# A change to a kernel

A Trainium2 kernel in raw Bass. Each change is traced through the code before it is run; then its result is given, and at the end why.

## The inputs

From the reference program:

~~~python
D_MODEL = 1024
BATCH = 1
SEQ = 1024
DEPTH = 2
GRID_W = 64
CTX_LEN = 256
N_MIXERS = 3
HEAD_DIM = 64
ROT_FREQS = HEAD_DIM // 4
ROPE_THETA = 10000.0
Q_BLOCK = 128
DIFF_HEADS = D_MODEL // (2 * HEAD_DIM)
DIFF_V_DIM = 2 * HEAD_DIM
SWA_Q_HEADS = D_MODEL // HEAD_DIM
SWA_KV_HEADS = 4
SWA_GROUP = SWA_Q_HEADS // SWA_KV_HEADS
WINDOW = 128
FOURIER_GROUPS = 4
FOURIER_GROUP_DIM = D_MODEL // FOURIER_GROUPS
N_GROUPS = 4
EXPERTS_PER_GROUP = 8
N_EXPERTS = N_GROUPS * EXPERTS_PER_GROUP
TOP_K = 2
D_EXPERT = 512
MOE_BLOCK = 128
EPS = 1e-6
NEG_INF = -1e30
kernel_name = 'hybrid_diffusion_trunk_diffattn_swa_fnet_hmoe'
_drawn_inputs = setup_inputs
def setup_inputs(seed: int = 0) -> dict:
    key = jax.random.key(seed)
    ks = iter(jax.random.split(key, 40))
    def nrm(shape, scale):
        return scale * jax.random.normal(next(ks), shape, jnp.float32)
    d = D_MODEL
    n_a = len(range(0, DEPTH, N_MIXERS))
    n_b = len(range(1, DEPTH, N_MIXERS))
    n_f = len(range(2, DEPTH, N_MIXERS))
    return {
        'x': nrm((BATCH, SEQ, d), 1.0),
        'c': nrm((BATCH, d), 1.0),
        'ctx': nrm((BATCH, CTX_LEN, d), 1.0),
        'c_ctx': nrm((d,), 1.0),
        'ada_w': nrm((DEPTH, d, 6 * d), 0.5 * d ** -0.5),
        'ada_b': nrm((DEPTH, 6 * d), 0.02),
        'norm1_g': 1.0 + nrm((DEPTH, d), 0.05),
        'norm2_g': 1.0 + nrm((DEPTH, d), 0.05),
        'a_wqkv': nrm((n_a, d, 3 * DIFF_HEADS * 2 * HEAD_DIM), d ** -0.5),
        'a_wo': nrm((n_a, DIFF_HEADS * DIFF_V_DIM, d), (DIFF_HEADS * DIFF_V_DIM) ** -0.5),
        'a_q_norm': 1.0 + nrm((n_a, HEAD_DIM), 0.05),
        'a_k_norm': 1.0 + nrm((n_a, HEAD_DIM), 0.05),
        'a_lambda_q1': nrm((n_a, HEAD_DIM), 0.1),
        'a_lambda_k1': nrm((n_a, HEAD_DIM), 0.1),
        'a_lambda_q2': nrm((n_a, HEAD_DIM), 0.1),
        'a_lambda_k2': nrm((n_a, HEAD_DIM), 0.1),
        'a_subln_g': 1.0 + nrm((n_a, DIFF_V_DIM), 0.05),
        'b_wqkv': nrm((n_b, d, (SWA_Q_HEADS + 2 * SWA_KV_HEADS) * HEAD_DIM), d ** -0.5),
        'b_wo': nrm((n_b, SWA_Q_HEADS * HEAD_DIM, d), (SWA_Q_HEADS * HEAD_DIM) ** -0.5),
        'b_q_norm': 1.0 + nrm((n_b, HEAD_DIM), 0.05),
        'b_k_norm': 1.0 + nrm((n_b, HEAD_DIM), 0.05),
        'b_sink': nrm((n_b, SWA_Q_HEADS), 0.5),
        'f_wo': nrm((n_f, d, d), d ** -0.5),
        'r_w1': nrm((DEPTH, d, N_GROUPS), d ** -0.5),
        'r_b1': nrm((DEPTH, N_GROUPS), 0.01),
        'r_w2': nrm((DEPTH, N_GROUPS, d, EXPERTS_PER_GROUP), d ** -0.5),
        'r_b2': nrm((DEPTH, N_GROUPS, EXPERTS_PER_GROUP), 0.01),
        'e_w13': nrm((DEPTH, N_EXPERTS, d, 2 * D_EXPERT), d ** -0.5),
        'e_w2': nrm((DEPTH, N_EXPERTS, D_EXPERT, d), D_EXPERT ** -0.5),
    }
def setup_inputs(seed=0):
    import zlib
    import numpy as np
    out = dict(_drawn_inputs(seed))
    spreads = {}
    factors = {'norm1_g': 4.963,
     'a_q_norm': 8.0,
     'a_k_norm': 8.0,
     'a_lambda_q1': 4.972,
     'a_lambda_q2': 8.0,
     'a_lambda_k2': 4.891,
     'a_subln_g': 3.336,
     'b_q_norm': 8.0,
     'b_k_norm': 8.0,
     'b_sink': 8.0,
     'r_b1': 8.0,
     'r_b2': 8.0}
    for name, (base, spread) in spreads.items():
        noise = np.random.default_rng([zlib.crc32(name.encode()), seed]).standard_normal(out[name].shape)
        drawn = base * np.exp(spread * noise) if base else spread * noise
        out[name] = __import__('jax').numpy.asarray(drawn.astype(out[name].dtype))
    for name, factor in factors.items():
        out[name] = (out[name] * factor).astype(out[name].dtype)
    return out
~~~

## The kernel

This version passes the check below. Parts that the changes do not touch are left out, as marked.

~~~python
import math
import concourse.bass as bass
from concourse import mybir
F32 = mybir.dt.float32
BF16 = mybir.dt.bfloat16
F32R = mybir.dt.float32r
I32 = mybir.dt.int32
ALU = mybir.AluOpType
ACT = mybir.ActivationFunctionType
AX = mybir.AxisListType.X
P = 128
D = 1024
KD = D // P
SEQ, CTX = 1024, 256
TX, TC = SEQ // P, CTX // P
# ... lines 16 to 18 left out
HD = 64
# ... lines 20 to 23 left out
NE = NG * EPG
# ... lines 25 to 29 left out
FIXED = [[16], [0, 1, 2]]
# ... lines 31 to 44 left out
def row_plan(l):
    order, own = row_order(l)
    units, first, at = [], [0] * NE, 0
    for r in order:
        first[r] = GRAIN * at
# ... lines 50 to 56 left out
    first[own] = P * len(units)
    return units, first, own
UNITS, FIRST, OWN = zip(*(row_plan(l) for l in range(2)))
assert all([r for r, at, size in UNITS[l][0]] == list(range(NE - len(FIXED[l]), NE)) for l in range(2))
NU = [len(units) for units in UNITS]
NBT = max(NU) + 1 + NFB + 1
EMPTY = 1 << 20
TILES = [TA, TX]
# ... lines 65 to 70 left out
def build(nc, x, c, ctx, c_ctx, ada_w, ada_b, norm1_g, norm2_g, a_wqkv, a_wo, a_q_norm, a_k_norm,
# ... lines 72 to 119 left out
        def __init__(self, tag, at=None):
# ... lines 121 to 127 left out
    psum = nc.alloc_psum_tensor("psum", [P, 8, HALF], F32)
# ... lines 129 to 139 left out
    class Chain:
        def __init__(self, name):
            self.sem, self.base, self.n = sem(name), 0, 0
        def link(self, eng, ins):
            self.n += 1
            ins.then_inc(self.sem, 1)
            eng.wait_ge(self.sem, self.base + self.n)
# ... lines 147 to 156 left out
    dvec, poolc = Chain("s_dve_chain"), Chain("s_pool_chain")
# ... lines 158 to 198 left out
    A = Arena("qkv", Q.at)
# ... lines 200 to 210 left out
    A = Arena("ada", after_qkv)
# ... lines 212 to 216 left out
    A = Arena("prep1", after_qkv)
    vstg = A("vstg", [P, TA, 256])
    A = Arena("tail", arena0_at + 178304)
# ... lines 220 to 223 left out
    A = Arena("prep")
# ... lines 225 to 283 left out
    def load_x(sp, l, t):
# ... lines 285 to 289 left out
        else:
            src = ctx[0, (t - TX) * P:(t - TX + 1) * P, :] if t >= TX else x[0, t * P:(t + 1) * P, :]
            if t >= 2:
                sp.wait_ge(s_pxn, t - 1)
            sp.dma_start(pxt0[:, t % 2], src).then_inc(s_px[t % 2], 16)
# ... lines 295 to 297 left out
    def sp_ahead(sp, l):
        sp.wait_ge(s_fbtab, l + 1)
        if l == 0:
            for t in range(2):
                load_x(sp, 1, t)
            for s in range(2):
                sp.dma_start(pg2[:, s], mod_d[0, s:s + 1, 5 * D:].broadcast_to([P, D])).then_inc(s_pg, 16)
# ... lines 305 to 346 left out
        for par in range(2):
# ... lines 348 to 369 left out
    def pe_front(pe, l):
# ... lines 371 to 419 left out
        for u in units:
            s = u.n
            first = s == 0
# ... lines 423 to 473 left out
    def act_small_loads(act, step):
        if step == 0:
            act.dma_start(sinks[:, :], b_sink.broadcast_to([P, 16])).then_inc(s_small, 16)
            act.dma_start(subg[:, :], a_subln_g.rearrange("o e -> e o")).then_inc(s_small, 16)
            for l in range(2):
                act.dma_start(brt[:, l, 0:NG], r_b1[l:l + 1, :].broadcast_to([P, NG])).then_inc(s_small, 16)
                act.dma_start(brt[:, l, NG:], r_b2[l:l + 1].rearrange("o g e -> o (g e)").broadcast_to([P, NE])).then_inc(s_small, 16)
# ... lines 481 to 487 left out
    def act_first_loads(act):
# ... lines 489 to 491 left out
        for dst, src in vecs:
            act.dma_start(dst, src.broadcast_to([P, HD])).then_inc(s_adabias, 16)
        act.wait_ge(s_adazero, 1)
        for l in range(2):
            for j in range(4):
                act.dma_start(adab[32 * j:32 * j + 2, 3 * l:3 * l + 3], ada_b[l:l + 1, :].rearrange("o (p j n) -> j o p n", p=3, j=4)[j].broadcast_to([2, 3, HALF])).then_inc(s_adabias, 16)
# ... lines 498 to 501 left out
    def act_front(act, l):
        units = UNIT[l]
        def weigh(t):
# ... lines 505 to 509 left out
            nc.scalar.activation(pu[:, t % 2], py2[:, t % 2, 0], ACT.Copy, scale=wsel[:, 0, tile:tile + 1]).then_inc(s_py0, 1)
# ... lines 511 to 527 left out
        def evac(u):
# ... lines 529 to 533 left out
            nc.scalar.activation(qstg[:, u.par, 0, 0:nb], psum[:, 2 + u.par, 0:nb * P].rearrange("p (b n) -> p b n", b=nb), ACT.Copy).then_inc(s_qhi, 1)
# ... lines 535 to 541 left out
        def take(u):
            act.wait_ge(s_qacc, u.U + 1)
            if u.kind == "v":
                at = (u.chunk - 4) * HALF
                nc.scalar.activation(V[:, u.t, at:at + HALF], psum[:, u.par, :], ACT.Copy).then_inc(s_qaccfree, 1)
# ... lines 547 to 602 left out
    def act_value_pairs(act):
        for g, (a, b) in enumerate(PAIRS):
# ... lines 605 to 607 left out
            nc.scalar.activation(vp[:, 0], psum[:, 7 * g % 4, :], ACT.Copy).then_inc(s_vc, 1)
    def pool_rstd(pool, dst, src, half, ready, request):
        settled(pool, *request)
        poolc.link(pool, nc.gpsimd.tensor_scalar(src, src, EPS, None, ALU.add))
        nc.gpsimd.tensor_tensor(dst, src, half, ALU.pow).then_inc(ready, 1)
    def pool_front(pool, l):
# ... lines 614 to 616 left out
        def rotate(u):
# ... lines 618 to 622 left out
            src = qxn[:, par, 0:heads * HD].rearrange("p (h a b f) -> p h a b f", a=2, b=2, f=16)
# ... lines 624 to 683 left out
    def dve_front(dve, l):
# ... lines 685 to 710 left out
        def low(u):
            if u.heads:
                m = u.heads // 2 * P
                dve.wait_ge(s_qhi, u.R + 1)
                nc.vector.tensor_tensor(qstg[:, u.par, 1].rearrange("p b n -> p (b n)")[:, 0:m], psum[:, 2 + u.par, 0:m],
                                        qstg[:, u.par, 0].bitcast(F32).rearrange("p b n -> p (b n)")[:, 0:m], ALU.subtract).then_inc(s_qev, 1)
        def rotate(u):
# ... lines 718 to 722 left out
            nc.vector.tensor_tensor(xn3, psum[:, par, 0:n].rearrange("p (h d) -> p h d", d=HD),
                                    qrs[:, par, 0:heads].unsqueeze(2).broadcast_to([P, heads, HD]), ALU.mult).then_inc(s_qxn, 1)
# ... lines 725 to 781 left out
    def dve_value_pairs(dve):
        V_ = nc.vector
# ... lines 784 to 803 left out
        V_.tensor_tensor(B12, B12, B11, ALU.subtract).then_inc(s_vd, 1)
        sums(1)
        for g, (a, b) in enumerate(PAIRS):
# ... lines 807 to 815 left out
            V_.tensor_tensor(A12, A12, vS[:, g % 2, 1], ALU.subtract).then_inc(s_vd, 1)
# ... lines 817 to 833 left out
    def load_router_columns(sp, l):
        for s in range(2 - l):
            for n, src in enumerate([mod_d[l, s, 4 * D:5 * D], mod_d[l, s, 3 * D:4 * D], norm2_g[l]]):
                sp.dma_start(rcol[:, s, n], src.rearrange("(k p) -> p k", p=P), allow_slow_non_contiguous=True).then_inc(s_rcol, 16)
# ... lines 838 to 843 left out
    A = Arena("out", after_V)
    oT = A("oT", [P, KD, NTOK])
    oT1 = nc.alloc_sbuf_tensor_at("out_oT1", [P, KD, SEQ], F32, offset=A.at - 4 * KD * SEQ)
    A = Arena("att0", A.at)
    KQ_AT = A.at
# ... lines 849 to 852 left out
        A.at = KQ_AT + (n + 1) * 8 * D * 4
# ... lines 854 to 871 left out
    A = Arena("att1")
# ... lines 873 to 875 left out
    A = Arena("att1b", KQ_AT)
# ... lines 877 to 891 left out
    def load_head(sp, h, only=None):
# ... lines 893 to 909 left out
    def load_q(sp, t, half):
        src = qk_d[4 * half:4 * half + 4, :, :, t * P:(t + 1) * P]
        for rows in range(2):
            for m in range(2):
                sp.dma_start(aq1[64 * rows:64 * rows + 64, half, m].bitcast(F32).rearrange("d u x n -> d (u x) n"),
                             src[:, :, 64 * m:64 * m + 64, :].rearrange("u x d n -> d (u x) n")).then_inc(s_aq[half], 16)
# ... lines 916 to 920 left out
        for par in range(2):
# ... lines 922 to 1016 left out
    def act_att0(act):
# ... lines 1018 to 1038 left out
        for n, (h, t) in enumerate(UNITS0):
# ... lines 1040 to 1044 left out
            nc.scalar.activation(aT0[:, n % 2, 0:4, :], psum[:, 6, 0:4 * P].rearrange("p (b n) -> p b n", n=P), ACT.Copy).then_inc(s_took[0], 1)
# ... lines 1046 to 1102 left out
    def pe_att1(pe):
        NU = len(UNITS1)
# ... lines 1105 to 1159 left out
    def act_att1(act):
        NU = len(UNITS1)
# ... lines 1162 to 1176 left out
        for n, (t, j) in enumerate(UNITS1):
            act.wait_ge(s_turn[0], N0 + n + 1)
            nc.scalar.activation(aT1[:, n % 2, 0:4, :], psum[:, 6, :].rearrange("p (b n) -> p b n", n=P), ACT.Copy).then_inc(s_took[0], 1)
# ... lines 1180 to 1182 left out
            if total > 8:
                nc.scalar.activation(aT1[:, n % 2, 8:total, :], psum[:, 6, 0:(total - 8) * P].rearrange("p (b n) -> p b n", n=P), ACT.Copy).then_inc(s_took[2], 1)
# ... lines 1185 to 1187 left out
    def dve_att1(dve):
        NU = len(UNITS1)
        def peak(n, m):
            if n >= NU:
# ... lines 1192 to 1195 left out
            dvec.link(dve, nc.vector.reduce_max(mx[:, n % 2, m:m + 1], psum[:, 3 * m:3 * m + 3, :].rearrange("p b n -> p (b n)")[:, 0:width], AX, negate=True))
            nc.vector.tensor_tensor(nmax[:, n % 2, m:m + 1], mx[:, n % 2, m:m + 1], negsink[:, h:h + 1], ALU.min).then_inc(s_nmax, 1)
        def weigh(n):
            if n >= NU:
# ... lines 1200 to 1202 left out
            dvec.link(dve, nc.vector.tensor_tensor(rden[:, q], den[:, q], es[:, q], ALU.add))
# ... lines 1204 to 1232 left out
    s_pinfree, s_y, s_x1, s_x1ss, s_x1rs, s_h, s_h2 = [sem(n) for n in ("s_pinfree", "s_y", "s_x1", "s_x1ss", "s_x1rs", "s_h", "s_h2")]
    s_h2t, s_h2ta, s_h2td, s_rl, s_rld = [sem(n) for n in ("s_h2t", "s_h2ta", "s_h2td", "s_rl", "s_rld")]
    s_x1st = [sem("s_x1st0"), sem("s_x1st1")]
    s_h2st = [sem("s_h2st0"), sem("s_h2st1")]
# ... lines 1237 to 1243 stand in the diff
    x1 = A("x1", [P, 2, D])
    xsq = A("sq", [P, 2, D])
    hm = A("hm", [P, 2, D])
    h2 = A("h2", [P, 2, D])
    xt1 = nc.alloc_sbuf_tensor_at("post_xt1", [P, 2, D], F32, offset=KQ_AT + 2 * D * 4)
    assert A.at <= KQ_AT + 8 * D * 4
    R = Arena("route", arena0_at + 178304)
    chosen = R("chosen", [P, 2, TA, NE])
    both = R("both", [P, TA, NE])
# ... lines 1253 to 1257 left out
    parts_ = R("parts", [P, 3, TA])
# ... lines 1259 to 1266 left out
    A = Arena("postc", KQ_AT + 16 * D * 4)
    h2T = A("h2T", [P, 2, KD, P])
    xss = A("ss", [P, 2])
    xrs = A("rs", [P, 2])
    bc1 = A("bc1", [P, 1, 4, D])
    wrs = A("wrs", [P, 2, KD, NG + NE])
# ... lines 1273 to 1279 stand in the diff
    fixany = R("fixany", [P, 2, NE])
    headrow = R("headrow", [P, 2, 3])
    headval = R("headval", [P, 2, TA, 2], BF16)
    def sp_post(sp, l):
        def step(t, par):
            T = TA * l + t
            if l:
                src = xs_d[ds(t * P, P), :]
            else:
                src = ctx[0, (t - TX) * P:(t - TX + 1) * P, :] if isinstance(t, int) and t >= TX else x[0, ds(t * P, P), :]
            sp.wait_ge(s_pinfree, T + 1)
            sp.dma_start(XT[l][:, par], src).then_inc(s_pin[par], 16)
# ... lines 1292 to 1304 stand in the diff
        def turn(T, par):
            pe.wait_ge(s_x1, T + 3)
            pe.wait_ge(s_h2ta, T + 1)
            pe.wait_ge(s_h2td, T + 1)
            for k in range(KD):
                ins = nc.tensor.transpose(psum[:, 4 + k // 4, (k % 4) * P:(k % 4 + 1) * P], x1[:, par, k * P:(k + 1) * P], ident)
# ... lines 1311 to 1351 left out
    def dve_pick(dve, l, t):
        V_ = nc.vector
        L = lambda ins: dvec.link(dve, ins)
# ... lines 1355 to 1369 left out
        V_.tensor_tensor(edist[:, t:t + 1], tops[:, 2:3], tops[:, 1:2], ALU.subtract)
# ... lines 1371 to 1373 left out
    def dve_fixed(dve, l):
        far, first, count = 1e6, float(FIXED[l][0]), float(len(FIXED[l]))
        for number, place in ((iota[:, 0:NE], fixrow[:, :]), (col(0), fixcol[:, :])):
            w = place.shape[1]
            nc.vector.tensor_scalar(fixany[:, 0, 0:w], number, first, None, ALU.is_ge)
            dvec.link(dve, nc.vector.tensor_scalar(fixany[:, 1, 0:w], number, first + count, None, ALU.is_lt))
            dvec.link(dve, nc.vector.tensor_tensor(fixany[:, 0, 0:w], fixany[:, 0, 0:w], fixany[:, 1, 0:w], ALU.mult))
            dvec.link(dve, nc.vector.tensor_scalar(fixany[:, 1, 0:w], number, far, far, ALU.mult, ALU.add))
            dvec.link(dve, nc.vector.tensor_tensor(fixany[:, 0, 0:w], fixany[:, 0, 0:w], fixany[:, 1, 0:w], ALU.mult))
            dvec.link(dve, nc.vector.tensor_tensor(place, fixany[:, 0, 0:w], number, ALU.add))
        for n, r in enumerate(range(NE - len(FIXED[l]), NE)):
            nc.vector.memset(headrow[:, 0, n:n + 1], float(GRAIN * ROOM[l][r]))
            nc.vector.memset(headrow[:, 1, n:n + 1], float(FIRST[l][r] + 1))
        for q in range(2):
            nc.vector.tensor_copy(headval[:, q, :, 0], col(1 + q).broadcast_to([P, TA]))
            ins = nc.vector.tensor_copy(headval[:, q, :, 1], cst[:, C_TOK:C_TOK + TA])
        dvec.link(dve, ins)
    def dve_post(dve, l):
        for n in range(2):
            nc.vector.tensor_copy(rowmap[:, n], col(3 + 2 * l + n).broadcast_to([P, P]))
        nc.vector.tensor_copy(expmap[:, :], col(0).broadcast_to([P, P]))
        dvec.link(dve, nc.vector.memset(pre[:, 0], 0.0))
# ... lines 1396 to 1400 left out
        def router_weights(s):
            col_of = lambda n: rcol[:, s, n].unsqueeze(2).broadcast_to([P, KD, NG + NE])
            dve.wait_ge(s_rcol, 96 + 48 * l)
            dvec.link(dve, nc.vector.scalar_tensor_tensor(rcol[:, s, 0], rcol[:, s, 0], 1.0, rcol[:, s, 2], ALU.add, ALU.mult))
            nc.vector.tensor_tensor(wrs[:, s], wrt[:, l], col_of(0), ALU.mult)
            dvec.link(dve, nc.vector.tensor_tensor(wsh[:, s], wrt[:, l], col_of(1), ALU.mult))
# ... lines 1407 to 1410 left out
        def upper(T, par):
            dve.wait_ge(s_h2t, T + 1)
# ... lines 1413 to 1423 stand in the diff
            nc.vector.scalar_tensor_tensor(logits[:, t, :], psum[:, 6 + par, 0:NG + NE], xrs[:, par:par + 1], rbias[:, s], ALU.mult, ALU.add).then_inc(s_rld, 1)
            dve.wait_ge(s_rld, T + 3)
        def step(t, par):
            T = TA * l + t
            s = int(t >= TX)
# ... lines 1429 to 1440 stand in the diff
            upper(T, par)
            if begin:
                dve.wait_ge(s_bcd, 1 + s + 2 * l)
            last = t == TILES[l] - 1
# ... lines 1445 to 1448 left out
            if last:
                ins.then_inc(s_rtp, 1)
            else:
                dvec.link(dve, ins)
# ... lines 1453 to 1457 left out
    def act_post(act, l):
        if l == 0:
            for s in s_x1st + s_h2st:
                act.sem_inc(s, 16)
            act.sem_inc(s_h2ta, 1)
        def lower(t, par):
            T = TA * l + t
            act.wait_ge(s_h2t, T + 1)
            nc.scalar.activation(h2T[:, par, 0:4, :], psum[:, 4, :].rearrange("p (b n) -> p b n", b=4), ACT.Copy).then_inc(s_h2ta, 1)
            act.wait_ge(s_h2, T + 1)
            act.dma_start(h2_d[ds(t * P, P), :], h2[:, par]).then_inc(s_h2st[par], 16)
        def step(t, par):
            T = TA * l + t
            act.wait_ge(s_x1, T + 3)
            if l:
                act.wait_ge(s_h2, T - 1)
            nc.scalar.activation((hm if l else xsq)[:, par], x1[:, par], ACT.Square, scale=1 / 32, accum_out=xss[:, par:par + 1]).then_inc(s_x1ss, 1)
            act.dma_start(xs_d[ds(t * P, P), :], x1[:, par]).then_inc(s_x1st[par], 16)
            lower(t, par)
        tile_steps(act, TILES[l], step)
    def pool_post(pool, l):
        def step(t, par):
            T = TA * l + t
            pool_rstd(pool, xrs[:, par:par + 1], xss[:, par:par + 1], neghalf[:, 0:1], s_x1rs, (s_x1ss, T + 1))
        tile_steps(pool, TILES[l], step, poolc, 1)
# ... lines 1483 to 1489 stand in the diff
    xg = M("xg", [P, 2, D])
    xT = M("xT", [P, KD, P])
# ... lines 1492 to 1503 left out
    A = Arena("route1", M_X + 4 * D)
# ... lines 1505 to 1524 left out
    fbn = R("fbn", [P, 2, NE])
# ... lines 1526 to 1530 left out
    def dve_route(dve, l):
        nt, fb0 = TILES[l], NU[l]
        V_ = nc.vector
        L = lambda ins: dvec.link(dve, ins)
        small = slice(0, NE)
        tp, tm = 10 * l, 8 * l
        f0, nf = FIXED[l][0], len(FIXED[l])
        dve.wait_ge(s_rtm, tm + 1)
        headrank = psum[:, 6, 0:nt * nf].rearrange("p (t f) -> p t f", f=nf)
        row = lambda n: headrow[:, n, 0:nf].unsqueeze(1).broadcast_to([P, nt, nf])
# ... lines 1541 to 1551 left out
        for q in range(2):
            V_.tensor_tensor(onlane[:, q, 0:nt], iota.unsqueeze(1).broadcast_to([P, nt, P]),
                             headlane[:, q, 0:nt].unsqueeze(2).broadcast_to([P, nt, P]), ALU.is_equal).then_inc(s_rtp, 1)
        dve.wait_ge(s_rtm, tm + 2)
        V_.scalar_tensor_tensor(key[:, :], psum[:, 1, 0:NE], float(NE), fixrow[:, :], ALU.mult, ALU.subtract)
        L(V_.scalar_tensor_tensor(keycol[small], psum[small, 3, 0:1], float(NE), fixcol[small], ALU.mult, ALU.subtract))
# ... lines 1558 to 1562 left out
        V_.tensor_scalar(headtab[:, 1:2], psum[:, 2, 1:2], 0.0, float(EMPTY), ALU.is_equal, ALU.mult)
        L(V_.tensor_scalar(headtab[:, 0:1], psum[:, 2, 1:2], 256.0, -256.0, ALU.mult, ALU.add))
        L(V_.tensor_tensor(headtab[:, 0:1], psum[:, 2, 0:1], headtab[:, 0:1], ALU.add))
# ... lines 1566 to 1571 stand in the diff
        L(V_.tensor_copy(exptab[:, 0:NE], psum[:, 5, 0:NE]))
        dve.sem_inc(s_exptab, 1)
        dve.wait_ge(s_rtm, tm + 6)
        every = lambda row: row.unsqueeze(1).broadcast_to([P, nt, NE])
        rank = psum[:, 7, 0:nt * NE].rearrange("p (t e) -> p t e", e=NE)
        p3 = placed[:, 0:nt]
# ... lines 1578 to 1584 stand in the diff
        L(V_.tensor_copy(fbn[:, 0], fbi[:, 1]))
        L(V_.tensor_tensor_scan(cum[:, :], ones[:, 0:NE], fbn[:, 0], 0.0, ALU.mult, ALU.add))
        V_.tensor_scalar(blkcount[:, l:l + 1], cum[:, NE - 1:NE], 1.0, None, ALU.add)
# ... lines 1588 to 1594 stand in the diff
        L(V_.tensor_tensor(p3, rank, b3, ALU.add))
        for q in range(2):
            ins = V_.tensor_tensor(mine[:, q, 0:nt], chosen[:, q, 0:nt], p3, ALU.mult)
# ... lines 1598 to 1605 left out
        for q in range(2):
            ins = V_.tensor_tensor(onblk[:, q, 0:nt], iota[:, 0:NBT].unsqueeze(1).broadcast_to([P, nt, NBT]),
                                   blkf[:, q, 0:nt].unsqueeze(2).broadcast_to([P, nt, NBT]), ALU.is_equal)
            ins.then_inc(s_rt, 1)
        dve.wait_ge(s_rt, 2 * (l + 1))
        for q in range(2):
            V_.tensor_tensor(value[:, q, 0:nt, 1], onblk[:, q, 0:nt], cst[:, C_TOK:C_TOK + nt].unsqueeze(2).broadcast_to([P, nt, NBT]), ALU.mult)
            V_.tensor_tensor(onlane[:, q, 0:nt], iota.unsqueeze(1).broadcast_to([P, nt, P]),
                             lane[:, q, 0:nt].unsqueeze(2).broadcast_to([P, nt, P]), ALU.is_equal).then_inc(s_rtp, 1)
# ... lines 1615 to 1617 left out
        V_.tensor_scalar(table[:, 1, rest], tile, 0.0, float(EMPTY), ALU.is_equal, ALU.mult)
        L(V_.tensor_scalar(table[:, 0, rest], tile, 256.0, -256.0, ALU.mult, ALU.add))
        L(V_.tensor_tensor(table[:, 0, rest], code, table[:, 0, rest], ALU.add))
# ... lines 1621 to 1629 stand in the diff
        L = lambda ins: dvec.link(dve, ins)
        u = lambda n: parts_[:, n, 0:nt]
        dve.wait_ge(s_rta, 2 * l + 1)
# ... lines 1633 to 1638 left out
    def dve_fallback_table(dve, l):
        V_ = nc.vector
        L = lambda ins: dvec.link(dve, ins)
        L(V_.tensor_tensor(cmp_[:, :, :], cum[:, :].unsqueeze(1).broadcast_to([P, NFB, NE]),
                           iota[:, 0:NFB].unsqueeze(2).broadcast_to([P, NFB, NE]), ALU.is_le))
# ... lines 1644 to 1647 left out
    def act_route(act, l):
# ... lines 1649 to 1652 left out
        act_take_x(act, UBASE[l] + l)
        act.wait_ge(s_rt, 2 * (l + 1))
        for q in range(2):
            ins = nc.scalar.activation(value[:, q, 0:nt, 0], onblk[:, q, 0:nt], ACT.Copy, scale=col(1 + q))
        ins.then_inc(s_rta, 1)
# ... lines 1658 to 1663 stand in the diff
        if l == 0:
            pool.dma_start(xg[0:16, 0, 0:P], consts[0:16, 0:P]).then_inc(s_ys[0], 16)
            pool.wait_ge(s_ys[0], 16)
    def pe_route(pe, l):
        nt, tp = TILES[l], 10 * l
        f0, nf = FIXED[l][0], len(FIXED[l])
# ... lines 1670 to 1692 left out
        nc.tensor.matmul(rank, rowmap[small, 0], byrank[small].unsqueeze(1).broadcast_to([NE, nt, NE]), start=False, stop=True).then_inc(s_rtm, 1)
# ... lines 1694 to 1703 left out
    s_xg = [sem("s_xg0"), sem("s_xg1")]
    s_ys = [sem("s_ys0"), sem("s_ys1")]
    s_xt, s_xta, s_xtd, s_gate, s_sil, s_hh, s_ht, s_hte, s_y0, s_ya, s_yd, s_xz = [
# ... lines 1707 to 1727 stand in the diff
                        if (r, piece) not in chunk[l]:
                            chunk[l][r, piece] = count
                            new.append((count, r, piece))
                            count += 1
                        done[chunk[l][r, piece]] = (l, n, what)
                    steps[1] += 1
                    ready[l, n, what] = steps[1]
                plan.append((l, i, new))
        return plan, chunk, ready, {n: ready[at] for n, at in done.items()}, count
# ... lines 1737 to 1747 stand in the diff
        w2v = e_w2[l].rearrange("e (p k) f -> p e k f", p=P)
        experts = {}
        for pl, i, new in PLAN:
            for n, r, piece in new:
                if pl != l or not first <= n - CHUNKS[0] * l < last:
                    continue
                if r not in experts:
                    experts[r] = sp.value_load(exptab[0:1, r:r + 1], min_val=0, max_val=NE - 1)
                if n >= RING:
                    sp.wait_ge(s_used, FREED[n - RING])
                e = experts[r]
                src = w2v[:, ds(e, 1), :, :] if piece == 2 else w13v[:, ds(e, 1), 4 * piece:4 * piece + 4, :]
# ... lines 1760 to 1781 stand in the diff
        def gather(i):
            if i > nu:
                return
            if i >= 2:
                pool.wait_ge(s_xt, 2 * (xbase + i - 1))
            pool.indirect_dma_start(xg[:, i % 2], None, h2_d, bass.IndirectOffsetOnAxis(toktab[:, i:i + 1], 0),
                                    bounds_check=NTOK - 1, oob_is_err=False).then_inc(s_xg[i % 2], 16)
# ... lines 1789 to 1793 left out
        for s in s_h2st:
            pool.wait_ge(s, post_stored(l))
# ... lines 1796 to 1800 left out
        for i in range(nu):
# ... lines 1802 to 1804 left out
        scatter(nu - 1)
        pool_fallback(pool, l)
        for par in range(2):
            pool.wait_ge(s_ys[par], 16 + 16 * ys_count(l, par) if par == 0 else 16 * ys_count(l, par))
    def ys_count(l, par):
        return sum((NU[n] + 1 - par) // 2 for n in range(l + 1))
    def xg_count(l, i):
        return 16 * ((NU[0] + 2 - i % 2) // 2 * l + i // 2 + 1)
    def pe_moe(pe, l):
        nu, base, xbase = NU[l], UBASE[l], UBASE[l] + l
        def turn_x(i):
            pe.wait_ge(s_xg[i % 2], xg_count(l, i))
            cols = xg[:, i % 2].rearrange("p (c k) -> p k c", k=KD)
            for half in range(2):
                for k in range(4 * half, 4 * half + 4):
                    ins = nc.tensor.transpose(psum[:, 2 + half, (k % 4) * P:(k % 4 + 1) * P], cols[:, k], ident)
                ins.then_inc(s_xt, 1)
# ... lines 1822 to 1826 left out
        def arrived(i, piece):
            for r, at, size in UNITS[l][i]:
                n = CHUNK[l][r, piece]
                pe.wait_ge(s_ring[slot_of(n)], 16 * loads_of(n))
        def gate_up(i, between=None):
            pe.wait_ge(s_xta, xbase + i + 1)
            pe.wait_ge(s_xtd, xbase + i + 1)
            for half in range(2):
                arrived(i, half)
                for k in range(4):
                    for bank in range(2):
                        for r, part in columns(i):
                            ins = nc.tensor.matmul(psum[part, bank, :], xT[:, 4 * half + k, part], ring[:, slot_of(CHUNK[l][r, half]), k, bank * DE:(bank + 1) * DE],
# ... lines 1840 to 1845 left out
        def down(i):
            pe.wait_ge(s_hte, base + i + 1)
            if base + i:
                pe.wait_ge(s_ya, base + i)
                pe.wait_ge(s_yd, base + i)
            arrived(i, 2)
            for h in range(2):
                for k in range(4):
                    for r, part in columns(i):
                        ins = nc.tensor.matmul(psum[part, 5 + h, :], hT2[:, k, part], ring[:, slot_of(CHUNK[l][r, 2]), k, h * HALF:(h + 1) * HALF],
                                               start=(k == 0), stop=(k == 3))
                ins.then_inc(s_used if h else s_y0, 1)
        def turn_h(i):
            pe.wait_ge(s_hh, base + i + 1)
            cols = hh[:, :].rearrange("p (c k) -> p k c", k=4)
            for k in range(4):
                ins = nc.tensor.transpose(psum[:, 4, k * P:(k + 1) * P], cols[:, k], ident)
            ins.then_inc(s_ht, 1)
        pe_idle(12, 3)
        turn_x(0)
# ... lines 1866 to 1874 stand in the diff
    def used_by(l, i, what):
        return READY[l, i, what]
    def act_moe(act, l):
        nu, base, xbase = NU[l], UBASE[l], UBASE[l] + l
        def take_x(i):
            act.wait_ge(s_xt, 2 * (xbase + i) + 1)
            nc.scalar.activation(xT[:, 0:4, :], psum[:, 2, :].rearrange("p (b n) -> p b n", b=4), ACT.Copy).then_inc(s_xta, 1)
# ... lines 1882 to 1886 left out
        def take_y(i):
            act.wait_ge(s_used, used_by(l, i, "down"))
            if ys_need(l, i):
                act.wait_ge(s_ys[i % 2], ys_need(l, i))
            nc.scalar.activation(yo[:, i % 2, HALF:], psum[:, 6, :], ACT.Copy).then_inc(s_ya, 1)
        for i in range(nu + 1):
            if i < nu:
                silu(i)
                take_x(i + 1)
            if i and l == 0:
                take_y(i - 1)
        act_fallback(act, l)
    def ys_need(l, i):
        before = (NU[0] + 1 - i % 2) // 2 * l + i // 2
        return 16 * before + 16 * (i % 2 == 0) if before else 0
    def dve_moe(dve, l):
        nu, base, xbase = NU[l], UBASE[l], UBASE[l] + l
        def take_x(i):
            dve.wait_ge(s_xt, 2 * (xbase + i) + 2)
            nc.vector.tensor_copy(xT[:, 4:8, :], psum[:, 3, :].rearrange("p (b n) -> p b n", b=4)).then_inc(s_xtd, 1)
        def multiply(i):
            dve.wait_ge(s_sil, base + i + 1)
            dve.wait_ge(s_used, used_by(l, i, "up"))
            nc.vector.tensor_tensor(hh[:, :], psum[:, 1, :], sg[:, :], ALU.mult).then_inc(s_hh, 1)
        def take_h(i):
            dve.wait_ge(s_ht, base + i + 1)
            nc.vector.tensor_copy(hT2[:, :, :], psum[:, 4, :].rearrange("p (b n) -> p b n", b=4)).then_inc(s_hte, 1)
        def take_y(i):
            dve.wait_ge(s_y0, base + i + 1)
            if ys_need(l, i):
                dve.wait_ge(s_ys[i % 2], ys_need(l, i))
            if l == 0:
                nc.vector.tensor_copy(yo[:, i % 2, 0:HALF], psum[:, 5, :]).then_inc(s_yd, 1)
            else:
                dve.wait_ge(s_fg, 16)
# ... lines 1922 to 1935 stand in the diff
    s_ow = [sem("s_ow0"), sem("s_ow1")]
    s_ox, s_ope, s_oea, s_oed, s_oys, s_oidx = [sem(n) for n in ("s_ox", "s_ope", "s_oea", "s_oed", "s_oys", "s_oidx")]
    s_ow2, s_fg = sem("s_ow2"), sem("s_fg")
    counts = {}
    def fallback_loop(eng, l, body):
        n = eng.value_load(blkcount[0:1, l:l + 1], min_val=1, max_val=NFB + 1)
        n = eng.snap(n, min_val=1, max_val=NFB + 1)
        before = counts.get((eng, 0), 0)
# ... lines 1944 to 1948 left out
    def sp_fallback(sp, l):
        w13v = e_w13[l].rearrange("e (p k) f -> p e k f", p=P)
# ... lines 1951 to 1965 left out
    def pool_fallback(pool, l):
        par = NU[l] % 2
        pool.wait_ge(s_xt, 2 * (UBASE[l] + NU[l] + l + 1))
        def body(b, B):
            nc.gpsimd.tensor_copy(gidx[:, :], toktab[:, ds(b + NU[l] + 1, 1)])
            nc.gpsimd.tensor_copy(sidx[:, :], rowtab[:, ds(b + NU[l], 1)]).then_inc(s_oidx, 1)
# ... lines 1972 to 1981 left out
    def pe_fallback(pe, l):
        nu, base = NU[l], UBASE[l]
        par = nu % 2
        pe.wait_ge(s_xta, base + nu + l + 1)
        pe.wait_ge(s_xtd, base + nu + l + 1)
        def body(b, B):
# ... lines 1988 to 2008 left out
            pe.wait_ge(s_ya, base + nu)
            pe.wait_ge(s_yd, base + nu)
# ... lines 2011 to 2015 left out
    def act_fallback(act, l):
        if l == 0:
            act.sem_inc(s_oea, 3)
        def body(b, B):
# ... lines 2020 to 2022 left out
            nc.scalar.activation(xT[:, 0:4, :], psum[:, 2, :].rearrange("p (b n) -> p b n", b=4), ACT.Copy).then_inc(s_oea, 1)
            act.wait_ge(s_ope, 4 * B + 8)
            if l == 0:
                nc.scalar.activation(yof[:, HALF:], psum[:, 6, :], ACT.Copy).then_inc(s_oea, 1)
# ... lines 2027 to 2029 left out
    def dve_fallback(dve, l):
        if l == 0:
            dve.sem_inc(s_oed, 4)
        def body(b, B):
# ... lines 2034 to 2036 left out
            nc.vector.tensor_copy(xT[:, 4:8, :], psum[:, 3, :].rearrange("p (b n) -> p b n", b=4)).then_inc(s_oed, 1)
# ... lines 2038 to 2048 left out
    A = Arena("last")
# ... lines 2050 to 2056 left out
    def last_ahead(sp):
        for t in range(3):
            sp.dma_start(fxa[:, t], xs_d[t * P:(t + 1) * P, :]).then_inc(s_fin[0], 16)
        sp.wait_ge(s_used, used_by(1, len(UNITS[1]) - 1, "down"))
# ... lines 2061 to 2065 left out
    def act_last(act):
        for t in range(TX):
            act.wait_ge(s_fyin[t], 16)
            nc.scalar.activation(fu[:, t], fy[:, t, 0], ACT.Copy, scale=wsel[:, 0, t:t + 1]).then_inc(s_fw, 1)
# ... lines 2070 to 2086 left out
    with nc.Block() as block:
        @block.sync
        def _(sp):
            for l in range(2):
# ... lines 2091 to 2097 stand in the diff
            sp_last(sp)
        @block.gpsimd
        def _(pool):
# ... lines 2101 to 2136 left out
_INS = ["x", "c", "ctx", "c_ctx", "ada_w", "ada_b", "norm1_g", "norm2_g", "a_wqkv", "a_wo", "a_q_norm", "a_k_norm",
        "a_lambda_q1", "a_lambda_k1", "a_lambda_q2", "a_lambda_k2", "a_subln_g", "b_wqkv", "b_wo", "b_q_norm",
        "b_k_norm", "b_sink", "r_w1", "r_b1", "r_w2", "r_b2", "e_w13", "e_w2"]
# ... lines 2140 to 2186 left out
~~~

## The check

Each version is built for the chip and then run in the instruction-level simulator with its race detector on. The run must end, and the outputs must be finite and agree with the reference within bounds. A version can fail by a data race, a semaphore race, a deadlock, NaN or inf, wrong values, a read of memory that it has not written, or a refusal by the build. The simulator fills memory that was never written with NaN and refuses most reads of bytes that still belong to an earlier tile.

## Change 1, to the kernel above

~~~diff
--- before.py
+++ after.py
@@ -1237,7 +1237,8 @@
     s_bc, s_bcd = [sem("s_bc0"), sem("s_bc1")], sem("s_bcd")
     s_wrs, s_rsh = sem("s_wrs"), sem("s_rsh")
     A = Arena("post")
-    bc = A("bc", [P, 2, 4, D])
+    bc = A("bc", [P, 4, D])
+    A.at += 4 * 4 * D
     xt = A("xt", [P, 2, D])
     assert A.at <= after_V
     A = Arena("postb", KQ_AT)
@@ -1273,7 +1274,9 @@
     wsh = A("wsh", [P, 2, KD, NG + NE])
     wshsum = A("wshsum", [P, 2, NG + NE])
     rbias = A("rbias", [P, 2, NG + NE])
-    BC, XT = [bc, bc1], [xt, xt1]
+    XT = [xt, xt1]
+    def rows_of(l, s, n):
+        return bc1[:, 0, n] if l or s else bc[:, n]
     assert A.at <= arena0_at + 178304
     fixrow = R("fixrow", [P, NE])
     fixcol = R("fixcol", [P, 1])
@@ -1292,13 +1295,16 @@
             if isinstance(t, int) and t < 2 - l:
                 for n, src in enumerate([mod_d[l, t:t + 1, 2 * D:3 * D], mod_d[l, t:t + 1, 3 * D:4 * D],
                                          mod_d[l, t:t + 1, 4 * D:5 * D], norm2_g[l:l + 1, :]]):
-                    sp.dma_start(BC[l][:, t, n], src.broadcast_to([P, D])).then_inc(s_bc[t], 16)
-            if l and t == 1:
-                sp_moe_fixed(sp, 0, EARLY)
+                    sp.dma_start(rows_of(l, t, n), src.broadcast_to([P, D])).then_inc(s_bc[t], 16)
+            if t == 1:
+                sp_moe_fixed(sp, l, [1, 0][l], [2, 3][l])
         tile_steps(sp, TILES[l], step)
         if l:
             sp.wait_ge(s_y, TA + TX)
-            sp_moe_fixed(sp, EARLY, AHEAD)
+            sp_moe_fixed(sp, l, 3, AHEAD[l])
+        else:
+            sp.wait_ge(s_h2, TX)
+            sp_moe_fixed(sp, l, 0, 1)
     def pin_count(T, par):
         return 8 * (T - par + 2)
     def pe_post(pe, l):
@@ -1413,11 +1419,11 @@
             nc.vector.tensor_copy(h2T[:, par, 4:8, :], psum[:, 5, :].rearrange("p (b n) -> p b n", b=4)).then_inc(s_h2td, 1)
         def scaled(T, par, s):
             dve.wait_ge(s_x1rs, T + 1)
-            nc.vector.scalar_tensor_tensor(hm[:, par], x1[:, par], xrs[:, par:par + 1], BC[l][:, s, 2], ALU.mult, ALU.mult).then_inc(s_h, 1)
+            nc.vector.scalar_tensor_tensor(hm[:, par], x1[:, par], xrs[:, par:par + 1], rows_of(l, s, 2), ALU.mult, ALU.mult).then_inc(s_h, 1)
         def shifted(T, par, s):
             dve.wait_ge(s_h, T + 1)
             dve.wait_ge(s_h2st[par], 8 * (T - par + 2))
-            nc.vector.tensor_tensor(h2[:, par], hm[:, par], BC[l][:, s, 1], ALU.add).then_inc(s_h2, 1)
+            nc.vector.tensor_tensor(h2[:, par], hm[:, par], rows_of(l, s, 1), ALU.add).then_inc(s_h2, 1)
         def logit(T, t, par, s):
             dve.wait_ge(s_rl, T + 1)
             dve.wait_ge(s_wrs, 3 + 3 * l + s)
@@ -1429,12 +1435,12 @@
             begin = t in (0, TX)
             if begin:
                 dve.wait_ge(s_bc[s], 64 * (1 + l))
-                nc.vector.scalar_tensor_tensor(BC[l][:, s, 2], BC[l][:, s, 2], 1.0, BC[l][:, s, 3], ALU.add, ALU.mult).then_inc(s_bcd, 1)
+                nc.vector.scalar_tensor_tensor(rows_of(l, s, 2), rows_of(l, s, 2), 1.0, rows_of(l, s, 3), ALU.add, ALU.mult).then_inc(s_bcd, 1)
             dve.wait_ge(s_pin[par], pin_count(T, par))
             dve.wait_ge(s_y, T + 1)
             dve.wait_ge(s_x1st[par], 8 * (T - par + 2))
             y = psum[:, 2 * par:2 * par + 2, :].rearrange("p b n -> p (b n)")
-            dvec.link(dve, nc.vector.tensor_tensor(x1[:, par], y, BC[l][:, s, 0], ALU.mult))
+            dvec.link(dve, nc.vector.tensor_tensor(x1[:, par], y, rows_of(l, s, 0), ALU.mult))
             dvec.link(dve, nc.vector.tensor_tensor(x1[:, par], x1[:, par], XT[l][:, par], ALU.add))
             dve.sem_inc(s_x1, 1)
             dve.sem_inc(s_pinfree, 1)
@@ -1483,7 +1489,6 @@
     s_rt, s_rta, s_rtp, s_rtm, s_exptab = sem("s_rt"), sem("s_rta"), sem("s_rtp"), sem("s_rtm"), sem("s_exptab")
     s_fbtab = sem("s_fbtab")
     RING = 9
-    HEAD = [4, 9]
     M = Arena("moe")
     ring = M("ring", [P, RING, 4, D])
     after_ring = M.at
@@ -1566,6 +1571,7 @@
         L(V_.tensor_tensor(headtab[:, 0:1], headtab[:, 0:1], headtab[:, 1:2], ALU.add))
         L(V_.tensor_copy(rowtab[:, 0:1], headtab[:, 0:1]))
         V_.tensor_scalar(toktab[:, 0:1], rowtab[:, 0:1], 1, None, ALU.arith_shift_right).then_inc(s_rtp, 1)
+        L(V_.tensor_copy(fbn[:, 0], psum[:, 1, 0:NE]))
         dve.wait_ge(s_rtm, tm + 4)
         V_.tensor_scalar(byrank[small], psum[small, 4, 0:NE], col(0)[small], None, ALU.is_equal).then_inc(s_rtp, 1)
         dve.wait_ge(s_rtm, tm + 5)
@@ -1578,7 +1584,7 @@
         b3 = beyond[:, 0:nt]
         L(V_.tensor_copy(fbn[:, 1], psum[:, 6, NE:2 * NE]))
         V_.tensor_copy(ends[:, :], psum[:, 6, 0:NE])
-        L(V_.tensor_tensor(fbn[:, 0], psum[:, 1, 0:NE], fbn[:, 1], ALU.subtract))
+        L(V_.tensor_tensor(fbn[:, 0], fbn[:, 0], fbn[:, 1], ALU.subtract))
         L(V_.tensor_scalar(fbn[:, 0], fbn[:, 0], 0.0, float(P - 1), ALU.max, ALU.add))
         L(V_.tensor_copy(fbi[:, 0], fbn[:, 0]))
         L(V_.tensor_scalar(fbi[:, 1], fbi[:, 0], 7, None, ALU.arith_shift_right))
@@ -1588,7 +1594,6 @@
         L(V_.tensor_tensor(delta[:, :], cum[:, :], fbn[:, 0], ALU.subtract))
         L(V_.tensor_scalar(delta[:, :], delta[:, :], float(P), float(P * (fb0 + 1)), ALU.mult, ALU.add))
         L(V_.tensor_tensor(delta[:, :], delta[:, :], ends[:, :], ALU.subtract))
-        dve_take_x(dve, UBASE[l] + l)
         dve.wait_ge(s_rtm, tm + 7)
         L(V_.tensor_tensor(b3, rank, every(ends[:, :]), ALU.is_ge))
         L(V_.tensor_tensor(b3, b3, every(delta[:, :]), ALU.mult))
@@ -1621,9 +1626,6 @@
         L(V_.tensor_tensor(table[:, 0, rest], table[:, 0, rest], table[:, 1, rest], ALU.add))
         L(V_.tensor_copy(rowtab[:, rest], table[:, 0, rest]))
         V_.tensor_scalar(toktab[:, rest], rowtab[:, rest], 1, None, ALU.arith_shift_right).then_inc(s_rtp, 1)
-    def dve_take_x(dve, X):
-        dve.wait_ge(s_xt, 2 * X + 2)
-        nc.vector.tensor_copy(xT[:, 4:8, :], psum[:, 3, :].rearrange("p (b n) -> p b n", b=4)).then_inc(s_xtd, 1)
     def dve_shares(dve, l):
         nt = TILES[l]
         V_ = nc.vector
@@ -1658,6 +1660,8 @@
     def act_take_x(act, X):
         act.wait_ge(s_xt, 2 * X + 1)
         nc.scalar.activation(xT[:, 0:4, :], psum[:, 2, :].rearrange("p (b n) -> p b n", b=4), ACT.Copy).then_inc(s_xta, 1)
+        act.wait_ge(s_xt, 2 * X + 2)
+        nc.scalar.activation(xT[:, 4:8, :], psum[:, 3, :].rearrange("p (b n) -> p b n", b=4), ACT.Copy).then_inc(s_xtd, 1)
     def pool_route(pool, l):
         nc.gpsimd.memset(xg[:, :, :], 0.0).then_inc(s_xz, 1)
         pool.wait_ge(s_xz, l + 1)
@@ -1707,21 +1711,23 @@
         sem(n) for n in ("s_xt", "s_xta", "s_xtd", "s_gate", "s_sil", "s_hh", "s_ht", "s_hte", "s_y0", "s_ya", "s_yd", "s_xz")]
     UBASE = [0, NU[0]]
     SLOTS = [0, 1, 2, 7, 8, 3, 4, 5, 6]
-    EARLY, AHEAD = 3, 6
+    AHEAD, BEFORE_TABLE = [2, 6], [7, 10]
     def slot_of(n):
         return n % RING if n < CHUNKS[0] else SLOTS[(n - CHUNKS[0]) % RING]
     def loads_of(n):
         if n < CHUNKS[0]:
             return n // RING + 1
         return (CHUNKS[0] - slot_of(n) + RING - 1) // RING + (n - CHUNKS[0]) // RING + 1
+    def downs_at(i):
+        return {0: [0], 1: []}.get(i, [i - 1])
     def chunk_plan():
         plan, chunk, ready, done = [], [{}, {}], {}, {}
         steps, count = [0, 0], 0
         for l in range(2):
             for i in range(NU[l] + 1):
                 new = []
-                parts = {"half0": (i, 0), "up": (i, 1), "down": (i - 1, 2)}
-                for what, (n, piece) in parts.items():
+                parts = [("half0", i, 0), ("up", i, 1)] + [("down", n, 2) for n in downs_at(i)]
+                for what, n, piece in parts:
                     if not 0 <= n < NU[l]:
                         continue
                     for r, at, size in UNITS[l][n]:
@@ -1737,11 +1743,11 @@
     PLAN, CHUNK, READY, FREED, _ = chunk_plan()
     CHUNKS = [3 * (NE - 1) * (l + 1) for l in range(2)]
     assert _ == CHUNKS[1]
-    def sp_moe_fixed(sp, first, last):
-        for n, r, piece in PLAN[NU[0] + 1][2][first:last]:
-            e = FIXED[1][r - NE + len(FIXED[1])]
+    def sp_moe_fixed(sp, l, first, last):
+        for n, r, piece in PLAN[(NU[0] + 1) * l][2][first:last]:
+            e = FIXED[l][r - NE + len(FIXED[l])]
             assert piece < 2
-            src = e_w13[1, e].rearrange("(p k) f -> p k f", p=P)[:, 4 * piece:4 * piece + 4, :]
+            src = e_w13[l, e].rearrange("(p k) f -> p k f", p=P)[:, 4 * piece:4 * piece + 4, :]
             sp.dma_start(ring[:, slot_of(n)], src).then_inc(s_ring[slot_of(n)], 16)
     def sp_moe_loads(sp, l, first, last):
         w13v = e_w13[l].rearrange("e (p k) f -> p e k f", p=P)
@@ -1760,22 +1766,16 @@
                 sp.dma_start(ring[:, slot_of(n)].rearrange("p k f -> p (k f)"), src.rearrange("p o k f -> p (o k f)")).then_inc(s_ring[slot_of(n)], 16)
     def post_stored(l):
         return 16 + 16 * (TA // 2 if l == 0 else (TA + TX) // 2)
-    def sp_moe_first(sp, l):
+    def sp_moe(sp, l):
+        for s in s_x1st + s_h2st:
+            sp.wait_ge(s, post_stored(l))
+        sp.wait_ge(s_xg[0], xg_count(l, 0))
+        sp.wait_ge(s_exptab, l + 1)
+        sp_moe_loads(sp, l, AHEAD[l], BEFORE_TABLE[l])
+        sp.wait_ge(s_xg[1], xg_count(l, 1))
         if l:
-            for s in s_x1st + s_h2st:
-                sp.wait_ge(s, post_stored(l))
-        sp.wait_ge(s_exptab, l + 1)
-        sp_moe_loads(sp, l, AHEAD * l, HEAD[l])
-    def sp_moe(sp, l):
-        if l == 0:
-            for s in s_x1st + s_h2st:
-                sp.wait_ge(s, post_stored(l))
-        sp.wait_ge(s_xg[0], xg_count(l, 0))
-        sp_moe_loads(sp, l, HEAD[l], HEAD[l] + 2)
-        if l:
-            sp.wait_ge(s_xg[1], xg_count(l, 1))
             sp.dma_start(fg[:, :], mod_d[1, 0:1, 5 * D:].broadcast_to([P, D])).then_inc(s_fg, 16)
-        sp_moe_loads(sp, l, HEAD[l] + 2, 10 ** 6)
+        sp_moe_loads(sp, l, BEFORE_TABLE[l], 10 ** 6)
         sp_fallback(sp, l)
     def pool_moe(pool, l):
         nu, base, xbase = NU[l], UBASE[l], UBASE[l] + l
@@ -1866,9 +1866,15 @@
         for i in range(nu + 1):
             if i < nu:
                 gate_up(i, (lambda: pe_tables(pe, l)) if i == 0 else None)
+            if i == 0:
+                turn_h(0)
+                down(0)
+                turn_x(1)
+                continue
+            if i < nu:
                 turn_x(i + 1)
-            if i:
-                down(i - 1)
+            for n in downs_at(i):
+                down(n)
             if i < nu:
                 turn_h(i)
         pe_fallback(pe, l)
@@ -1922,14 +1928,16 @@
                 nc.vector.tensor_tensor(yo[:, i % 2, 0:HALF], psum[:, 5, :], fg[:, 0:HALF], ALU.mult).then_inc(s_yd, 1)
                 dve.wait_ge(s_used, used_by(l, i, "down"))
                 nc.vector.tensor_tensor(yo[:, i % 2, HALF:], psum[:, 6, :], fg[:, HALF:], ALU.mult).then_inc(s_ya, 1)
+        multiply(0)
+        take_h(0)
         dve_shares(dve, l)
         dve_fallback_table(dve, l)
-        for i in range(nu + 1):
+        take_x(1)
+        for i in range(1, nu + 1):
             if i < nu:
                 multiply(i)
                 take_x(i + 1)
-            if i:
-                take_y(i - 1)
+            take_y(i - 1)
             if i < nu:
                 take_h(i)
         dve_fallback(dve, l)
@@ -2091,7 +2099,6 @@
                 for part in (sp_front, sp_att, sp_post):
                     part(sp, l)
                     phase_end(sp)
-                sp_moe_first(sp, l)
                 sp_moe(sp, l)
                 sp_ahead(sp, l)
                 phase_end(sp)
~~~

### Trace

1. Hunks in order.
- `bc` shrinks to `[P, 4, D]`, with a gap of `4 * 4 * D` bytes before `xt`.
- `rows_of` sends `l or s` to `bc1`, otherwise to `bc`.
- `sp_post` loads fixed chunks early in layer 0 too: `(l, 1, 2)` at t == 1 and `(l, 0, 1)` after `s_h2 >= TX`.
- `dve_post` reads rows through `rows_of`.
- `HEAD` goes.
- `dve_route` copies PSUM bank 1 into `fbn[:, 0]` early and subtracts from SBUF later. `dve_take_x` goes.
- `act_take_x` takes banks 2 and 3 and increments `s_xta` and `s_xtd`.
- `AHEAD` and `BEFORE_TABLE` are lists. `downs_at` puts down(0) in trip 0 of the plan.
- `sp_moe_fixed` takes `l`. `sp_moe_first` merges into `sp_moe`.
- PE runs `turn_h(0)`, `down(0)`, `turn_x(1)` in trip 0. DVE runs `multiply(0)`, `take_h(0)` before `dve_shares` and the fallback table.

2. Space of `bc`. The old `bc` was 2*4*1024*4 = 32768 bytes. The new one is 16384 plus a gap of 16384, so `xt` keeps its offset. A ring slot is 4*1024*4 = 16384 bytes. If "post" and "moe" share the default base (the Arena class is left out), slot 0 is `bc`, slot 1 is the gap and slot 2 holds `xt`.

3. Does the early DMA into slot 1 overwrite live bytes in layer 0? `PLAN[0][2][1:2]` is chunk 1: unit 0 has only r = 31, so the chunks are (0, half0), (1, up), (2, down). Piece 1 satisfies `piece < 2`, and e = FIXED[0][31-32+1] = 16. The DMA is issued at t == 1, where the old code wrote `BC[0][:, 1, n]` to these same bytes. The s = 1 rows now go to `bc1`, so nothing else lives there.

4. Slot 0 is written after `sp.wait_ge(s_h2, TX)`, value 8. Tiles 0..7 use s = 0. `s_h2` is incremented by `shifted`, the last read of `rows_of(0, 0, 1)` for its tile. `scaled` is ordered before it by `dve.wait_ge(s_h, T + 1)`, and the row 0 read is linked through `dvec`. Tiles 8 and 9 have s = 1 and read `bc1`. The eighth increment therefore covers every `bc` reader.

5. `bc1` in layer 0: is it written before it is read, and does it collide? SP writes four rows with `s_bc[1]` += 64, and DVE waits `s_bc[s], 64 * (1 + l)` at t = 8. `bc1` sits in "postc" between `xrs` and `wrs`, which are separate allocations used in both layers. What attention left there is behind `phase_end`, whose body is left out; the old `bc` loads over the region before `after_V` relied on the same phase boundary. In layer 1 the rows are s = 0 only, `t < 2 - l`. Count 128 on `s_bc[0]` is 64 + 64.

6. Bank 1 in routing. `gate_up(0)` writes banks 0 and 1 and formerly waited for DVE's `s_xtd`, which followed the read of bank 1. Now ACT supplies `s_xtd`. Can the PE overwrite bank 1 while DVE still needs it? The new `L(V_.tensor_copy(fbn[:, 0], psum[:, 1, 0:NE]))` waits for its own completion and comes before `byrank` increments `s_rtp`. The PE's rank matmul consumes `byrank`, before `pe_moe`. So the copy is finished before `gate_up`. The value was already consumed by `key` after tm + 2, hence it is final. The later subtract reads `fbn[:, 0]` in place elementwise, and the `fbn[:, 1]` copy is linked. PSUM to SBUF with one PSUM input is legal on VectorE. The remaining DVE reads of this part are banks 5, 6 and 7, which the first half of `gate_up` leaves alone.

7. `act_take_x`: bank 3 is read after `s_xt >= 2X + 2`, the second increment of `turn_x(0)`. Both are ScalarE PSUM reads with an fp32 SBUF output. `s_xtd` now has two incrementing engines. DVE's next increment is `take_x(1)`, which waits for `turn_x(1)`; the PE issues that after `gate_up(0)` waited `s_xtd >= xbase + 1`. The increments are ordered through the PE, and each layer still has the same total. DVE loses its wait on `s_xt`; its following writes are routing buffers whose relation to `xT[:, 0:4]`, though not to `xT[:, 4:8]`, was already fixed by ACT's unsynchronised write.

8. Plan against PE order. Trip 0: half0(0), up(0), down(0). Trip 1: half0(1), up(1), none. Trip 2: half0(2), up(2), down(1). Trip nu: down(nu-1). The PE loop gives the same sequence, so READY and FREED match `s_used`. Load order equals use order, except that layer 0 loads chunk 1 before chunk 0. In layer 1, trip 0 has 3 + 3 + 3 = 9 chunks, exactly RING.

9. SP in `sp_moe`, layer 0: chunks 0 and 1 are preloaded, 2..6 follow `s_xg[0]` and `s_exptab`, then comes a wait for `s_xg[1]`. Does gather(1) need a later chunk? It needs the table, which needs `pe_tables` inside `gate_up(0)`, which uses chunks 0 and 1 only. No cycle. Layer 1: relative chunks 0..5 are preloaded (pieces 0 and 1, so the assert holds), and 6..9 are loaded next. Chunk 9 goes to slot 0 and waits FREED of chunk 0, half0(0), whose chunks 0..2 and `xg[0]` are already available. No cycle there either. `fg` still loads after `s_xg[1]`. Slots 4 to 6 still follow the waits on `s_x1st` and `s_h2st`.

10. Trip 0 handshake. `silu(0)` gives `s_sil`; `multiply(0)` waits it and up(0), gives `s_hh`; `turn_h(0)` gives `s_ht`; `take_h(0)` gives `s_hte`; `down(0)` runs; `turn_x(1)` waits gather(1), whose table DVE finished before `multiply(0)`. DVE then does `dve_shares`, the fallback table and `take_x(1)`. Closes.

11. Middle trip, i = 1: `gate_up(1)`, `turn_x(2)`, `turn_h(1)`; DVE `multiply(1)`, `take_x(2)`, `take_y(0)`, `take_h(1)`. Is `hT2` overwritten under down(0)? `take_h(1)` waits `s_ht >= base + 2`, from a transpose issued after down(0); the Trainium skill's TensorE page has MATMULs complete in program order. At i = 2, down(1) waits `s_ya` and `s_yd` at base + 1, given by `take_y(0)` in trip 1. Last trip: `take_y(nu-1)` after down(nu-1). Bank 4 is safe too, since `take_h(0)` precedes `multiply(1)` on DVE and `turn_h(1)` waits for that `s_hh`.

12. Do `hh` and `hT2`, now written before `dve_shares` and `dve_fallback_table`, share bytes with what those read or write? "route1" starts at `M_X + 4 * D` and may overlay the moe buffers. `parts_` is in R; `cmp_` and `cum` are declared in omitted lines, as is any PSUM read of banks 5 or 6 in those functions. The deciding lines are left out. The printed lines do show that `silu(0)` never waited for these functions, so their inputs already had to avoid `sg`, and `fbn` sits in R. No fault is shown.

13. Weighing. No printed line gives a cycle, an unordered access or a wrong count. The riskiest new access is `gate_up(0)` into bank 1 without DVE's former gate, closed by the linked `fbn` copy before `byrank`'s `s_rtp`. The residual risk is the overlay of step 12. The forecast is a pass.

Verdict before the run: it passes the check (chance of passing: 72 in 100).

### Result

The version passed the check. It also gave the right result on a Trainium2 chip.

## Why change 1 passed

A near version failed with a data race:

~~~text
PsumBankConflict: PSUM bank conflict (core 0): PE WRITE(psum) and the earlier DVE READ(psum) both use PSUM bank 1, partitions 0-31, and nothing orders them: the earlier instruction is DVE instruction #1172 and engine PE is only synchronized with DVE instructions through #1168.
Prior Instruction I-19542 : DVE TensorTensor out=[dt.float32@route_fbn_174_set:[[64, 128], [1, 32]]] in=[dt.float32@psum_set+512:[[4096, 128], [1, 32]], dt.float32@route_fbn_174_set+32:[[64, 128], [1, 32]]] op=AluOpType.subtract  update:S[s_dve_chain]++1
[cut]
~~~

From that version to this one:

~~~diff
--- before.py
+++ after.py
@@ -1572,4 +1572,5 @@
         L(V_.tensor_copy(rowtab[:, 0:1], headtab[:, 0:1]))
         V_.tensor_scalar(toktab[:, 0:1], rowtab[:, 0:1], 1, None, ALU.arith_shift_right).then_inc(s_rtp, 1)
+        L(V_.tensor_copy(fbn[:, 0], psum[:, 1, 0:NE]))
         dve.wait_ge(s_rtm, tm + 4)
         V_.tensor_scalar(byrank[small], psum[small, 4, 0:NE], col(0)[small], None, ALU.is_equal).then_inc(s_rtp, 1)
@@ -1584,5 +1585,5 @@
         L(V_.tensor_copy(fbn[:, 1], psum[:, 6, NE:2 * NE]))
         V_.tensor_copy(ends[:, :], psum[:, 6, 0:NE])
-        L(V_.tensor_tensor(fbn[:, 0], psum[:, 1, 0:NE], fbn[:, 1], ALU.subtract))
+        L(V_.tensor_tensor(fbn[:, 0], fbn[:, 0], fbn[:, 1], ALU.subtract))
         L(V_.tensor_scalar(fbn[:, 0], fbn[:, 0], 0.0, float(P - 1), ALU.max, ALU.add))
         L(V_.tensor_copy(fbi[:, 0], fbn[:, 0]))
~~~

The weak point is PSUM bank 1. `dve_route` reads it for the fallback counts, and `gate_up(0)` then writes `psum[part, bank, :]` with `bank` 0 and 1. In the kernel before the change, `dve_take_x` stood after the subtract on DVE and incremented `s_xtd`, for which `gate_up` waits. Change 1 moves that increment to ACT in `act_take_x`, so it says nothing about a DVE read as late as the subtract's.

The near version still subtracted straight from `psum[:, 1, 0:NE]`. Its message names that DVE TensorTensor, #1172, as the read, and a PE write of bank 1, with PE ordered only through DVE #1168. The PE write is likely `gate_up(0)`, since the message does not name it.

Here `L(V_.tensor_copy(fbn[:, 0], psum[:, 1, 0:NE]))` reads the bank and waits for its own completion before `byrank` increments `s_rtp`. The PE's rank matmul consumes `byrank` before the gate matmuls, though the PE's own wait is left out. The later subtract touches only SBUF.

The conflict rule comes from the message. The Trainium skill's PSUM page adds that two engines at once in one bank and quadrant raise a hardware error. The chip run of this version gave the right result; no chip run of the near version is shown.

The trace in hindsight. The forecast was right, and step 6 decided it, with the true cause.

One statement in step 6 is false: "The remaining DVE reads of this part are banks 5, 6 and 7". After the copy, `byrank` also reads bank 4. The printed matmuls of `gate_up(0)` write only banks 0 and 1, and step 11 treats bank 4's later use, so the conclusion stands.

Step 12 overclaims with "The printed lines do show that `silu(0)` never waited": the body of `silu` is left out. Steps 5, 7 and 12 lean on unprinted layouts or phase boundaries, and step 6 on an unprinted PE wait. The result settles the doubts about `bc1` and the overlay of `hh` and `hT2` for this version's runs, with no race or wrong value reported.

To carry over. When a semaphore increment moves from one engine to another, list every earlier access of the old engine that it also ordered, here DVE's late read of PSUM bank 1, and find another wait that covers each.
